# A change to a kernel

A Trainium2 kernel in Tile for eight cores. Each change is traced through the code before it is run; then its result is given, and at the end why.

## The inputs

From the reference program:

~~~python
D_MODEL = 1024
BATCH = 1
SEQ = 1024
DEPTH = 2
GRID_W = 64
CTX_LEN = 256
HEAD_DIM = 64
NA_HEADS = 6
NA_DIM = NA_HEADS * HEAD_DIM
NA_ROWS = 8
NA_COLS = 16
NA_QBLOCK = 16
NA_KSPAN = 32
HG_HEADS = 6
HG_DK = 64
HG_DV = 64
HG_DIM = HG_HEADS * HG_DV
HG_CHUNK = 64
CONV_DIM = 256
CONV_WIDTH = 3
MIX_DIM = NA_DIM + HG_DIM + CONV_DIM
N_EXPERTS = 16
EXPERT_DIM = 512
EC_CAPACITY_FACTOR = 2
ROPE_BASE = 10000.0
NORM_EPS = 1e-6
N_MOD = 6
kernel_name = 'hybrid_na_hgrn2_shortconv_ecmoe_dit'
_drawn_inputs = setup_float32
def setup_float32(seed: int = 0) -> dict:
    key = jax.random.key(0)
    ks = jax.random.split(key, 20)
    nrm = jax.random.normal
    d = D_MODEL
    in_cols = sum(_in_sizes())
    return {
        'x': nrm(ks[0], (BATCH, SEQ, d), jnp.float32),
        'c': nrm(ks[1], (BATCH, d), jnp.float32),
        'ctx': nrm(ks[2], (BATCH, CTX_LEN, d), jnp.float32),
        'c_ctx': nrm(ks[3], (d,), jnp.float32),
        'w_mod': nrm(ks[4], (DEPTH, d, N_MOD * d), jnp.float32) * (0.5 * d ** -0.5),
        'b_mod': 0.02 * nrm(ks[5], (DEPTH, N_MOD * d), jnp.float32),
        'norm1_w': 1.0 + 0.1 * nrm(ks[6], (DEPTH, d), jnp.float32),
        'w_in': nrm(ks[7], (DEPTH, d, in_cols), jnp.float32) * d ** -0.5,
        'na_q_norm': 1.0 + 0.1 * nrm(ks[8], (DEPTH, HEAD_DIM), jnp.float32),
        'na_k_norm': 1.0 + 0.1 * nrm(ks[9], (DEPTH, HEAD_DIM), jnp.float32),
        'na_rpb': 0.5 * nrm(ks[10], (DEPTH, NA_HEADS, 2 * NA_ROWS - 1, 2 * NA_COLS - 1), jnp.float32),
        'hg_lb_logits': nrm(ks[11], (2, DEPTH, HG_HEADS * HG_DK), jnp.float32),
        'hg_norm': 1.0 + 0.1 * nrm(ks[12], (DEPTH, HG_DV), jnp.float32),
        'conv_w': nrm(ks[13], (DEPTH, CONV_WIDTH, CONV_DIM), jnp.float32) * CONV_WIDTH ** -0.5,
        'w_out': nrm(ks[14], (DEPTH, MIX_DIM, d), jnp.float32) * MIX_DIM ** -0.5,
        'norm2_w': 1.0 + 0.1 * nrm(ks[15], (DEPTH, d), jnp.float32),
        'w_router': nrm(ks[16], (DEPTH, d, N_EXPERTS), jnp.float32) * d ** -0.5,
        'w_exp_gate': nrm(ks[17], (DEPTH, N_EXPERTS, d, EXPERT_DIM), jnp.float32) * d ** -0.5,
        'w_exp_up': nrm(ks[18], (DEPTH, N_EXPERTS, d, EXPERT_DIM), jnp.float32) * d ** -0.5,
        'w_exp_down': nrm(ks[19], (DEPTH, N_EXPERTS, EXPERT_DIM, d), jnp.float32) * EXPERT_DIM ** -0.5,
    }
def setup_float32(seed=0):
    import zlib
    import numpy as np
    out = dict(_drawn_inputs(seed))
    spreads = {}
    factors = {'ctx': 2.939, 'na_q_norm': 8.0, 'na_k_norm': 8.0, 'na_rpb': 6.267, 'hg_norm': 3.305}
    for name, (base, spread) in spreads.items():
        noise = np.random.default_rng([zlib.crc32(name.encode()), seed]).standard_normal(out[name].shape)
        drawn = base * np.exp(spread * noise) if base else spread * noise
        out[name] = jnp.asarray(drawn.astype(out[name].dtype))
    for name, factor in factors.items():
        out[name] = (out[name] * factor).astype(out[name].dtype)
    return out
def setup_inputs():
    return {k: jnp.asarray(v).astype(jnp.bfloat16) for k, v in setup_float32(0).items()}
~~~

## The kernel

This version passes the check below. Parts that the changes do not touch are left out, as marked.

~~~python
import numpy as np
import ml_dtypes
import concourse.bass as bass
from concourse import mybir
from concourse.libnrt import PhysicalAddress
from concourse.replica_groups import get_dma_mask_from_physical, logical_to_physical_core_id
BF = mybir.dt.bfloat16
F32 = mybir.dt.float32
AF = mybir.ActivationFunctionType
ALU = mybir.AluOpType
AX = mybir.AxisListType
G8 = [list(range(8))]
T, C, TC = 128, 32, 160
RB = 4
# ... lines 15 to 28 left out
def _tables():
# ... lines 30 to 32 left out
    for m in range(128):
        hb, i = divmod(m, 64)
        blk, j = divmod(i, 16)
        src = hb * 64 + (blk ^ 1) * 16 + j
# ... lines 37 to 40 left out
    same = (s[:, None] // 32) == (s[None, :] // 32)
# ... lines 42 to 54 left out
    for c in range(8):
# ... lines 56 to 72 left out
        for q in range(128):
            r, col = 2 * c + q // 64, q % 64
# ... lines 75 to 82 left out
def kernel(tc, ins, outs):
    nc = tc.nc
    V, S, Gp, PE = nc.vector, nc.scalar, nc.gpsimd, nc.tensor
    tabs = {k: nc.inline_tensor(v, name="tab_" + k) for k, v in _tables().items()}
    pid = nc.partition_id()
    kb = (0xFE40 >> (pid * 2)) % 4
    def exch(items):
        with tc.collective(replica_groups=G8, shared_outs=[it[0] for it in items], sems=len(items)) as cc:
            incs = []
            for sem, (o, i, kind, pat) in zip(cc.sems, items):
                incs.append(cc.remote_dma_broadcast_einops(o, i, remote_sem=sem, **{kind: pat}))
# ... lines 94 to 97 left out
    with es:
        cp = es.enter_context(tc.sbuf_pool(name="cp", bufs=1))
        wp = es.enter_context(tc.sbuf_pool(name="wp", bufs=1))
        xp = es.enter_context(tc.sbuf_pool(name="xp", bufs=1))
        ps = es.enter_context(tc.psum_pool(name="ps", bufs=1))
        def b1(shape=(128, 512), dt=F32):
            return ps.tile(list(shape), dt, name="b1", tag="b1", bufs=4)
        def b2(shape=(128, 1024), dt=F32):
            return ps.tile(list(shape), dt, name="b2", tag="b2", bufs=2)
        def pe_warm(n, src=None):
            pw = b1()[:] if src is None else b2()[:, 0:512]
            src = cbf if src is None else src
            for _ in range(n):
                PE.matmul(pw, lhsT=src[:, 0:128], rhs=src[:, 0:512], start=True, stop=True, skip_group_check=True)
# ... lines 112 to 118 left out
        wrb = cp.tile([128, 2, 8, 16], BF, name="wrb")
# ... lines 120 to 127 left out
        cb2 = cp.tile([128, 256], BF, name="cb2")
# ... lines 129 to 135 left out
        nhalf = cp.tile([128, 1], F32, name="nhalf")
# ... lines 137 to 143 left out
        zp = cp.tile([128, 2, 164], BF, name="zp")
# ... lines 145 to 153 left out
        iota, thr, flip = cb2[:, 0:128], cb2[:, 128:256], cbf[:, 512:640]
# ... lines 155 to 158 left out
        rp = nc.dram_tensor("rp", [2, 26, 6, 128], BF)
        mcd, mcs = [], []
        def sigmoid_(out, in_):
            S.activation(out, in_, AF.Tanh, scale=0.5)
            V.tensor_scalar(out, out, 0.5, 0.5, ALU.mult, ALU.add)
        def rstd_(out, in_, scale):
            V.tensor_scalar(out, in_, scale, 1e-6, ALU.mult, ALU.add)
            return Gp.tensor_tensor(out, out, nhalf[0:out.shape[0]].to_broadcast(list(out.shape)), ALU.pow)
        def load_mc(l, eng):
            mc = cp.tile([128, 2, 6, 8], F32, name="mc", tag="mc", bufs=2)
            for v in range(2):
                eng.dma_start(out=mc[:, v], in_=modd[l][v].rearrange("(s p k) -> p s k", s=6, k=8))
            mcs.append(mc)
        def ring(src, gate=None):
            w = wp.tile([128, 8, 384], BF, name="win", tag="win", bufs=RB)
            n = src.shape[2]
            if gate is not None:
                Gp.tensor_copy(w[0:1, 0, 0:1], gate)
            nc.sync.dma_start(out=w[:, :, 0:n], in_=src)
            return w
        def load_wm(l):
            v_ = ins["w_mod"][l].rearrange("(p k) n -> p k n", k=8)
            return [ring(v_[:, :, 384 * hf:384 * hf + 384]) for hf in range(2)]
        WORD = [1, 4, 5, 0, 2, 6, 3, 8, 9, 7]
        def load_win(l, gate=None, i0=0, i1=10, out=None):
# ... lines 184 to 190 stand in the diff
            return [(ring(v_[:, :, n0:n1]), n0, n1) for n0, n1 in ((0, 384), (384, 768), (768, 1024))]
        def adaln(l, wms, bm, mm):
            nc.scalar.dma_start(out=bm, in_=ins["b_mod"][l:l + 1, :].to_broadcast([2, 768]))
            pm = b2()
            for hf in range(2):
                for k in range(8):
                    PE.matmul(pm[0:2, 512 * hf:512 * hf + 384], lhsT=csil[:, :, k], rhs=wms[hf][:, k], start=(k == 0), stop=(k == 7), skip_group_check=True)
            V.tensor_tensor(mm.rearrange("p (h f) -> p h f", h=2), pm[0:2].rearrange("p (h f) -> p h f", h=2)[:, :, 0:384], bm.rearrange("p (h f) -> p h f", h=2), ALU.add)
            exch([(modd[l][:].rearrange("a (r n) -> a r n", r=8), mm, "repeat", "R a n -> S a R n")])
# ... lines 200 to 210 left out
        with ExitStack() as stk:
# ... lines 212 to 214 left out
            nc.sync.dma_start(out=cvec[:, 0], in_=ins["c"][0].rearrange("(p k) -> p k", k=8))
            nc.sync.dma_start(out=cvec[:, 1], in_=ins["c_ctx"][:].rearrange("(p k) -> p k", k=8))
            v_ = ins["w_mod"][0].rearrange("(p k) n -> p k n", k=8)
            wm0 = [ring(v_[:, :, 0:384])]
            nc.sync.dma_start(out=xb, in_=ins["x"][0])
            nc.sync.dma_start(out=xcb, in_=ins["ctx"][0])
            wm0.append(ring(v_[:, :, 384:768]))
            wins = {0: load_win(0, None, 0, 1)}
            nc.scalar.dma_start(out=bm0, in_=ins["b_mod"][0:1, :].to_broadcast([2, 768]))
            nc.scalar.dma_start(out=cf[:], in_=tabs["cf"][:])
            for n, nm in enumerate(("norm1_w", "norm2_w")):
                nc.scalar.dma_start(out=nw[:, :, n], in_=ins[nm][:].rearrange("l (p k) -> p l k", k=8))
            V.memset(warm[:], 0.0)
            V.memset(nhalf[:], -0.5)
# ... lines 229 to 231 left out
            S.activation(warm[:], warm[:], AF.Tanh)
            sigmoid_(csg[:], cvec[:])
            V.tensor_tensor(csil[:], csg[:], cvec[:], ALU.mult)
            for l in range(2):
                nc.scalar.dma_start(out=zt[6 * l:6 * l + 6].rearrange("h (r q) -> h r q", r=26)[:, 2:17, 48:79], in_=ins["na_rpb"][l])
            for n, nm in enumerate(("na_q_norm", "na_k_norm")):
                for hf in range(2):
                    nc.scalar.dma_start(out=qkw[64 * hf:64 * hf + 64, :, n], in_=ins[nm][:].rearrange("l d -> d l"))
            for z in (vbd, khat):
                Gp.memset(z[:], 0.0)
            for v in range(2):
                Gp.memset(aw3[v][:], 0.0)
            Gp.memset(rst[:], 1.0)
            Gp.memset(rst[:, 0::160], 0.0)
            Gp.memset(rst[:, 128::160], 0.0)
            Gp.memset(rst16[:], 1.0)
            Gp.memset(rst16[:, 0::16], 0.0)
# ... lines 249 to 260 left out
            V.tensor_tensor(mm0.rearrange("p (h f) -> p h f", h=2), pm[0:2].rearrange("p (h f) -> p h f", h=2)[:, :, 0:384], bm0.rearrange("p (h f) -> p h f", h=2), ALU.add)
            (sem,) = cc0.sems
            mo_ = modd[0][:].rearrange("a (r n) -> a r n", r=8)
            cc0.wait_inc(sem, cc0.remote_dma_broadcast_einops(mo_, mm0, remote_sem=sem, repeat="R a n -> S a R n"), acquire=[mo_])
            load_mc(0, nc.sync)
            load_win(0, None, 1, 2, wins[0])
            nc.sync.dma_start(out=cbf[:], in_=tabs["cbf"][:])
            nc.sync.dma_start(out=pcs[:], in_=tabs["pc"][bass.ds(pid, 1)].rearrange("a p f -> (a p) f"))
            load_win(0, None, 2, RB, wins[0])
            for z in (qbd, zp, zed):
                V.memset(z[:], 0.0)
            nc.scalar.dma_start(out=hgw2[:], in_=ins["hg_norm"][:].rearrange("l v -> (l v)").unsqueeze(0).to_broadcast([128, 128]))
            for l in range(2):
                for j in range(3):
                    nc.scalar.dma_start(out=cw_[:, l, j], in_=ins["conv_w"][l, j].rearrange("(b p) -> p b", p=128))
            for l in range(2):
                nc.scalar.dma_start(out=rp[l].rearrange("r h q -> h r q"), in_=zt[6 * l:6 * l + 6].rearrange("h (r q) -> h r q", r=26))
            for d_ in range(2):
                nc.gpsimd.dma_start(out=lg[:, d_], in_=ins["hg_lb_logits"][d_].rearrange("l (b p) -> p l b", p=128))
# ... lines 280 to 288 left out
        for l in range(2):
# ... lines 290 to 293 left out
            def router_w():
                V.tensor_copy(wrf[:], wrb[:, l])
                for v in range(1 if last else 2):
                    V.tensor_tensor(wrs[:, v], wrb[:, l], aco[:, 1, v].unsqueeze(2).to_broadcast([128, 8, 16]), ALU.mult)
            ts_ = cp.tile([128, 2, 16], F32, name="ts", tag="ts")
            def router_b():
                nv = 1 if last else 2
                tb = cp.tile([128, 8, 16], F32, name="tb", tag="tb")
                for v in range(nv):
                    V.tensor_tensor(tb[:], wrf[:], mc[:, v, 3].unsqueeze(2).to_broadcast([128, 8, 16]), ALU.mult)
                    V.tensor_reduce(ts_[:, v], tb[:].rearrange("p k e -> p e k"), AX.X, ALU.add)
            def router_bp():
                nv = 1 if last else 2
                plb = b1()
                PE.matmul(plb[:, 0:16 * nv], lhsT=nhalf[:].to_broadcast([128, 128]), rhs=ts_[:, 0:nv].rearrange("p v e -> p (v e)"), start=True, stop=True, skip_group_check=True)
                S.activation(brow[:, 0:nv], plb[:, 0:16 * nv].rearrange("p (v e) -> p v e", v=nv), AF.Copy, scale=-2.0)
            def router_x(v, np_, xt, xnb, xT):
                for kk in range(2):
# ... lines 312 to 315 left out
                    src = pt[:, 0:4 * np_].rearrange("p (k t) -> p k t", k=4)
                    if kk:
                        V.tensor_copy(dst, src)
                    else:
                        S.activation(dst, src, AF.Copy)
                        S.activation(xnb[:], xt[:], AF.Square, accum_out=rst2[0:np_, v:v + 1])
                return rstd_(rst2[0:np_, v:v + 1], rst2[0:np_, v:v + 1], 1.0 / 1024)
            def router_l(v, np_, xt, xnb, af, xT):
# ... lines 324 to 326 left out
                V.scalar_tensor_tensor(af[:], plg[0:np_, 0:16], rst2[0:np_, v:v + 1], brow[0:np_, v], ALU.mult, ALU.add)
                mxr = cp.tile([128, 2], F32, name="mxr", tag="mxr", bufs=2)
# ... lines 329 to 334 left out
            def layer_params():
              for n in range(2):
                for v in range(2):
                    V.scalar_tensor_tensor(aco[:, n, v], mc[:, v, 3 * n + 1], 1.0, nw[:, l, n], ALU.add, ALU.mult)
            def gate_row(pool, v, n, tag, bufs, eng):
                lo = 2048 + 3072 * n
                np_ = 32 if v else 128
                gr = pool.tile([np_, 1024], F32, name="gr%d" % v, tag=tag, bufs=bufs)
                eng.dma_start(out=gr[:], in_=modd[l][v:v + 1, lo:lo + 1024].to_broadcast([np_, 1024]))
                return gr
            rw, cosw, cw, hgw = rws, cosws, cw_[:, l], hgw2[:, 64 * l:64 * l + 64]
            ex, exd = [], []
            with tc.sbuf_pool(name="ap%d" % l, bufs=1, reuse_waits="tile") as ap:
                def load_toe(hfs, toe=None):
                    if toe is None:
                        toe = ap.tile([128, 60, 64], BF, name="toe", tag="toe")
                    for hf in hfs:
                        v_ = bass.AP(rp[:].tensor, l * 26 * 768, [[1, 64], [768, 26], [128, 6], [1, 64]])
                        nc.sync.dma_start(out=toe[64 * hf:64 * hf + 64].rearrange("p (j h) q -> p j h q", h=6), in_=v_[:, bass.ds(rel1 + (1 - hf), 10), :, :])
                    return toe
                def norm_T(xn, np_, col0, n, v, outs_):
                    for kk in range(2):
# ... lines 357 to 360 left out
                        for k4 in range(4):
                            k = kk * 4 + k4
                            src = pt[:, k4 * np_:(k4 + 1) * np_]
                            dst = outs_[:, k, col0:col0 + np_]
                            if kk:
                                V.tensor_scalar(dst, src, aco[:, n, v, k:k + 1], mc[:, v, 3 * n, k:k + 1], ALU.mult, ALU.add)
                            else:
                                S.activation(dst, src, AF.Identity, scale=aco[:, n, v, k:k + 1], bias=mc[:, v, 3 * n, k:k + 1])
                manual = tc.manual_schedule(engines={ET.SP, ET.Activation, ET.DVE, ET.Pool, ET.PE})
                kall = ap.tile([128, 3, 1024], BF, name="kall", tag="k6", bufs=2)
                kct = ap.tile([128, 3, 256], BF, name="kct")
                vall = ap.tile([128, 8, 384], BF, name="vall", tag="k6", bufs=2)
                vcd = nc.dram_tensor("vcd%d" % l, [256, 384], BF)
                laall = ap.tile([128, 8, 6, 2], F32, name="laall")
                kvall = [ap.tile([128, 8, 6, 64], BF, name="kva%d" % g_, tag="kva%d" % g_) for g_ in range(2)]
                zrcv = ap.tile([128, 8, 8], BF, name="zrcv")
                mo1 = modd[1][:].rearrange("a (r n) -> a r n", r=8)
                attn = tc.collective(replica_groups=G8, shared_outs=[laall[:].rearrange("p r d g -> p r (d g)"), kall[:], kct[:], vcd[:], vall[:], kvall[0][:].rearrange("p r d v -> p r (d v)"), kvall[1][:].rearrange("p r d v -> p r (d v)"), zrcv[:]] + ([] if last else [mo1]), sems=8 if last else 9)
                with ExitStack() as stk:
                    cc = stk.enter_context(attn)
                    stk.enter_context(manual)
                    sems = list(cc.sems)
                    def exch_(items):
                        for o, i, kind, pat in items:
                            sem = sems.pop(0)
                            inc = cc.remote_dma_broadcast_einops(o, i, remote_sem=sem, **{kind: pat})
                            cc.wait_inc(sem, inc, acquire=[o])
# ... lines 388 to 407 stand in the diff
                    if l == 0:
                        pe_warm(8, xb)
                    def pfeat(ci, out):
                        w = wins[l][ci]
                        for b in range(3):
                            for k in range(8):
                                PE.matmul(out[:, b * 160:(b + 1) * 160], lhsT=w[:, k, b * 128:(b + 1) * 128], rhs=hT[:, k, :], start=(k == 0), stop=(k == 7), skip_group_check=True)
                    def ptok(ci):
                        w = wins[l][ci]
                        pl, pc_ = b1(), b1()
                        for k in range(8):
                            PE.matmul(pl[:, 0:384], lhsT=hT[:, k, 0:128], rhs=w[:, k, :], start=(k == 0), stop=(k == 7))
                        for k in range(8):
                            PE.matmul(pc_[0:32, 0:384], lhsT=hT[:, k, 128:160], rhs=w[:, k, :], start=(k == 0), stop=(k == 7))
                        return pl, pc_
                    def f960(name):
                        return ap.tile([128, 960], F32, name=name, tag="f960", bufs=4)
                    def h960(name):
                        return ap.tile([128, 960], BF, name=name, tag="h960", bufs=2)
# ... lines 427 to 443 left out
                    def qk_proj(n, ci):
                        p = b1()
                        pfeat(ci, p)
                        S.activation(qkf[:, 2 * n], p[:, 0:480], AF.Copy)
                        S.activation(sq[:, 480 * n:480 * n + 480], p[:, 0:480], AF.Square)
                    def qk_rot(n):
# ... lines 450 to 453 left out
                        Gp.tensor_tensor(v3(qkf[:, 2 * n]), v3(qkf[:, 2 * n]), cosw[:, n].unsqueeze(1).to_broadcast([128, 3, 160]), ALU.mult)
                        V.tensor_tensor(v3(qkf[:, 2 * n + 1]), v3(prt[:, 0:480]), sinT.unsqueeze(1).to_broadcast([128, 3, 160]), ALU.mult)
                    def gates(d_):
                        h_ = slice(480 * d_, 480 * d_ + 480)
                        if l == 0:
                            V.tensor_scalar(sg[:, h_], sg[:, h_], 0.5, 0.5, ALU.mult, ALU.add)
                        else:
                            for i in range(3 * d_, 3 * d_ + 3):
                                V.tensor_scalar(sg[:, i * 160:(i + 1) * 160], sg[:, i * 160:(i + 1) * 160], omlb[:, i:i + 1], lb[:, i:i + 1], ALU.mult, ALU.add)
# ... lines 463 to 466 left out
                    S.activation(sg[:, 0:480], pz[:, 0:480], AF.Tanh, scale=0.5)
# ... lines 468 to 470 left out
                    S.activation(sg[:, 480:960], pz[:, 512:992], AF.Tanh, scale=0.5)
# ... lines 472 to 474 left out
                    V.tensor_tensor(qkf[:, 3], qkf[:, 3], qkf[:, 2], ALU.add)
# ... lines 476 to 478 left out
                    Gp.tensor_scalar(kk_[:], sg[:], -1.0, 1.0, ALU.mult, ALU.add)
                    V.tensor_tensor_scan(pp[:], rst[:], gl[:], 0.0, ALU.mult, ALU.add)
                    S.activation(rs[:, 1], rs[:, 1], AF.Exp, scale=-0.5)
# ... lines 482 to 486 left out
                    V.tensor_tensor(v6(xi)[:, 0:3, 0:128], tot[:, 0:3, 0:1].to_broadcast([128, 3, 128]), v6(pp)[:, 0:3, 0:128], ALU.subtract)
                    Gp.tensor_tensor(v6(xi)[:, 0:3, 128:160], tot[:, 0:3, 1:2].to_broadcast([128, 3, 32]), v6(pp)[:, 0:3, 128:160], ALU.subtract)
# ... lines 489 to 491 left out
                    Gp.tensor_copy(lam[:], tot)
                    kco = h960("kco")
                    for d_ in (1, 0):
                        h_ = slice(480 * d_, 480 * d_ + 480)
                        V.tensor_tensor(kco[:, h_], kbr[:, h_], kk_[:, h_], ALU.mult)
                    pl, pc_ = ptok(2)
                    S.activation(v_l[:], pl[:, 0:384], AF.Copy)
                    S.activation(v_c[:], pc_[0:32, 0:384], AF.Copy)
                    exch_([
# ... lines 501 to 506 stand in the diff
                    S.activation(rs[:, 0], rs[:, 0], AF.Exp, scale=-0.5)
                    pl, pc_ = ptok(6)
                    S.activation(i_l[:], pl[:, 0:384], AF.Copy)
                    S.activation(i_c[:], pc_[0:32, 0:384], AF.Copy)
                    ptl = b1((128, 6, 128), BF)
                    ptc = b1((32, 6, 128), BF)
                    for d_ in (3, 4, 5, 0, 1, 2):
                        PE.transpose(ptl[:, d_], kco[:, d_ * 160:d_ * 160 + 128], identb)
# ... lines 515 to 519 left out
                    S.activation(kc[:], ptc[0:32], AF.Copy)
                    V.tensor_tensor(qkf[:, 1], qkf[:, 1], qkf[:, 0], ALU.add)
                    summ = ap.tile([128, 2, 6, 64], BF, name="summ", tag="summ")
                    pkc = b2()
                    for g_, (kx, ix) in enumerate(((kl, i_l), (kc, i_c))):
                        for d_ in range(6):
                            for hh in range(2):
                                h = (d_ % 3) * 2 + hh
                                PE.matmul(pkc[64 * hh:64 * hh + 64, 512 * g_ + d_ * 64:512 * g_ + d_ * 64 + 64], lhsT=kx[:, d_, 64 * hh:64 * hh + 64], rhs=ix[:, h * 64:h * 64 + 64], start=True, stop=True, skip_group_check=True)
                    V.tensor_copy(summ[:, 0].rearrange("p d v -> p (d v)"), pkc[:, 0:384])
                    S.activation(summ[:, 1].rearrange("p d v -> p (d v)"), pkc[:, 512:896], AF.Copy)
                    exch_([
# ... lines 532 to 537 stand in the diff
                    ph = b1()
                    pfeat(3, ph)
                    S.activation(hq[:], ph[:, 0:480], AF.Copy, scale=0.125)
                    u_s = ap.tile([128, 2, 160], BF, name="u_s")
                    bg = ap.tile([128, 2, 160], BF, name="bg")
                    cps = []
                    def conv_proj():
                        pa, pb_ = b1(), b1()
# ... lines 546 to 553 stand in the diff
                    V.tensor_tensor(v8(xq, 0), v8(pp, 0), v8(ee, 0)[:, :, 0:1].to_broadcast([128, 60, 8]), ALU.subtract)
                    qe = h960("qe")
                    S.activation(qe[:], xq[:], AF.Exp)
                    kwin = ap.tile([128, 3, 640], BF, name="kwin")
                    vwin = ap.tile([128, 5, 384], BF, name="vwin")
                    Gp.tensor_copy(kwin[:], kall[:, :, bass.ds(kb * 128, 640)])
                    for c in range(4):
                        Gp.tensor_copy(vbd[32 * c:32 * c + 32, :, c], i_l[32 * c:32 * c + 32, :].rearrange("p (h v) -> p h v", h=6))
                    xc = xp.tile([128, 6, 4, 32], F32, name="xc", tag="wu1")
                    Gp.tensor_tensor(xc[:, 0:3], vc5(pp)[:, 0:3, 0:4, 31:32].to_broadcast([128, 3, 4, 32]), vc5(pp)[:, 0:3, 0:4], ALU.subtract)
                    Gp.tensor_tensor(xc[:, 3:6], vc5(ee)[:, 3:6, 0:4], vc5(ee)[:, 3:6, 0:4, 0:1].to_broadcast([128, 3, 4, 32]), ALU.subtract)
                    ct = ap.tile([128, 6, 8], F32, name="ct")
                    Gp.tensor_tensor(ct[:, :, 0:4], vc5(pp)[:, :, 0:4, 31], vc5(ee)[:, :, 0:4, 0], ALU.subtract)
                    Gp.tensor_copy(ct[:, 0:3, 4:8], vc5(ee)[:, 0:3, 0:4, 0])
                    Gp.tensor_tensor(ct[:, 3:6, 4:8], tot[:, 3:6, 0:1].to_broadcast([128, 3, 4]), vc5(pp)[:, 3:6, 0:4, 31], ALU.subtract)
                    ntg = 1 if last else 2
                    wl = ap.tile([128, 2, 6, 16], F32, name="wl", tag="sgm", bufs=2)
                    for d_, (pl_, pc2) in ((0, (8, 0)), (1, (0, 8))):
                        q3 = slice(3 * d_, 3 * d_ + 3)
                        for g_, pos in ((0, pl_), (1, pc2)):
                            for tg in range(ntg):
                                V.tensor_tensor(wl[:, tg, q3, pos:pos + 8], laall[:, :, q3, g_].rearrange("p r d -> p d r"), segm[:, tg, q3, pos:pos + 8], ALU.mult)
                    w2 = ap.tile([128, 2, 6, 16], F32, name="w2", tag="sgm", bufs=2)
                    nw_ = ntg * 96
                    f2 = lambda t_: t_[:].rearrange("p g d s -> p (g d s)")[:, 0:nw_]
                    V.tensor_tensor_scan(f2(w2), rst16[:, 0:nw_], f2(wl), 0.0, ALU.mult, ALU.add)
                    we = ap.tile([128, 2, 6, 16], F32, name="we", tag="Y")
                    for tg in range(ntg):
                        V.tensor_tensor(we[:, tg, 0:3], w2[:, tg, 0:3, 15:16].to_broadcast([128, 3, 16]), w2[:, tg, 0:3], ALU.subtract)
# ... lines 583 to 590 left out
                    def khat_part(d_):
# ... lines 592 to 595 left out
                        for b in range(4):
                            n = 8 * (b + 1) if d_ == 0 else 32 - 8 * b
                            dst = X[:, o_:o_ + 15 * n].rearrange("p (c s) -> p c s", s=n)
                            eng = Gp if (b == 1 if d_ == 0 else b == 2) else V
                            if d_ == 0:
                                ref = v32(ee, 0)[:, :, 8 * b:8 * b + 1].to_broadcast([128, 15, n])
                                eng.tensor_tensor(dst, ref, v32(pp, 0)[:, :, 0:n], ALU.subtract)
                                k0 = 0
                            else:
                                ref = v32(pp, 1)[:, :, 8 * b + 7:8 * b + 8].to_broadcast([128, 15, n])
                                eng.tensor_tensor(dst, v32(xi, 1)[:, :, 8 * b:32], ref, ALU.subtract)
                                k0 = 8 * b
                            regs.append((b, n, o_, k0))
                            o_ += 15 * n
                        return X, Y, regs
                    def khat_mul(d_, X, Y, regs):
                        for b, n, o_, k0 in regs:
                            eng = Gp if (b == 2 if d_ == 0 else b == 1) else V
# ... lines 614 to 620 left out
                    def na_a(h):
                        pr, hh = h // 2, h % 2
                        rr = slice(64 * hh, 64 * hh + 64)
                        sp = b2()
                        q_ = qkT[rr, pr, 0:128]
                        PE.matmul(sp[:, 0:512], lhsT=q_, rhs=kwin[rr, pr, 0:512], start=True, stop=False, skip_group_check=True)
                        PE.matmul(sp[:, 512:640], lhsT=q_, rhs=kwin[rr, pr, 512:640], start=True, stop=False, skip_group_check=True)
                        for lh, rh in ((flip, toe[:, h::6]), (identb, nam[:].rearrange("p (j q) -> p j q", q=64))):
                            for n0, n1 in ((0, 512), (512, 640)):
                                PE.matmul(sp[:, n0:n1], lhsT=lh, rhs=rh[:, n0 // 64:n1 // 64], start=False, stop=lh is identb, skip_group_check=True)
                        PE.matmul(sp[:, 640:896], lhsT=q_, rhs=kct[rr, pr], start=True, stop=True, skip_group_check=True)
                        sps[h] = sp
                    def na_r(h):
                        sp = sps[h]
                        nm = ap.tile([128, 1], F32, name="nm", tag="nm", bufs=3)
                        V.tensor_reduce(nm[:], sp[:, 0:896], AX.X, ALU.max)
                        V.tensor_scalar(nm[:], nm[:], -0.125, None, ALU.mult)
                        pb = ap.tile([128, 896], BF, name="pb", tag="pb", bufs=2)
                        S.activation(pb[:], sp[:, 0:896], AF.Exp, scale=0.125, bias=nm[:], accum_out=sums[:, h:h + 1])
                        pbs[h] = pb
                    pts = {}
                    def na_t(h, on_v):
# ... lines 643 to 646 left out
                        pt = ap.tile([128, 7, 128], BF, name="pt", tag="pt", bufs=2)
                        if on_v:
                            V.tensor_copy(pt[:], ptp[:])
                        else:
                            S.activation(pt[:], ptp[:], AF.Copy)
# ... lines 652 to 657 left out
                    CH = ((0, 4, 1, 5), (2, 4, 3, 5))
# ... lines 659 to 661 left out
                    def ctx_s():
# ... lines 663 to 665 left out
                        for n in range(8):
                            g_, i = n // 4, n % 4
                            h = CH[g_][i]
                            pr, hh = h // 2, h % 2
                            rr = slice(64 * hh, 64 * hh + 64)
                            PE.matmul(sp[32 * i:32 * i + 32, 256 * g_:256 * g_ + 256], lhsT=qkT[rr, pr, 128:160], rhs=kct[rr, pr], start=True, stop=True, skip_group_check=True, tile_position=(64 * hh, 32 * i))
                        nm = ap.tile([128, 2], F32, name="nmc", tag="nm", bufs=3)
# ... lines 673 to 676 left out
                        for g_ in range(2):
                            S.activation(pb[:, g_], sp[:, 256 * g_:256 * g_ + 256], AF.Exp, scale=0.125, bias=nm[:, g_:g_ + 1], accum_out=sm[:, g_:g_ + 1])
                        cpb[0] = pb, sm
                    def ctx_n():
# ... lines 681 to 684 left out
                        for g_ in range(2):
                            V.tensor_scalar(pb[:, g_], pb[:, g_], sm[:, g_:g_ + 1], None, ALU.mult)
# ... lines 687 to 692 left out
                    def ctx_p():
# ... lines 694 to 697 left out
                        for h in range(6):
                            g_ = 0 if h in CH[0] else 1
                            i = CH[g_].index(h)
                            for j in range(2):
                                PE.matmul(pco[0:32, h * 64:h * 64 + 64], lhsT=pt[:, 2 * g_ + j, 32 * i:32 * i + 32], rhs=vct[:, j, h * 64:h * 64 + 64], start=(j == 0), stop=(j == 1), skip_group_check=True)
                        V.tensor_copy(mixc[:, 0:384], pco[0:32, 0:384])
                    kv = ap.tile([128, 6, 4, 64], BF, name="kv", tag="k6", bufs=2)
                    ptb = ap.tile([128, 6, 2, 128], BF, name="ptb", tag="ptb")
                    def gm_(d2):
                        if d2 == 1:
                            return gmask.unsqueeze(2).to_broadcast([128, 2, 2, 128])
                        return gmask[:, d2 // 2:d2 // 2 + 1].unsqueeze(2).to_broadcast([128, 2, 2, 128])
# ... lines 710 to 719 left out
                    def wk_mul(tg, d_, gi, eng, tag="f960", bufs=4):
                        q3 = slice(3 * d_, 3 * d_ + 3)
                        plan = ((0, 8 if d_ == 0 else 0), (1, 0 if d_ == 0 else 8)) if tg == 0 else ((1, 0 if d_ == 0 else 8),)
                        g_, pos = plan[gi]
                        wk = ap.tile([128, 8, 3, 64], BF, name="wk", tag=tag, bufs=bufs)
                        eng.tensor_tensor(wk[:], kvall[g_][:, :, q3], wb[:, tg, q3, pos:pos + 8].rearrange("p d r -> p r d").unsqueeze(3).to_broadcast([128, 8, 3, 64]), ALU.mult)
# ... lines 726 to 728 left out
                        for r in range(8):
                            PE.matmul(out[:, d_ * 192:d_ * 192 + 192], lhsT=identb, rhs=wk[:, r].rearrange("p d v -> p (d v)"), start=(gi == 0 and r == 0), stop=(gi == n - 1 and r == 7), skip_group_check=True)
                    mm_ = f960("mm") if not last else None
                    mm_ = mm_ if last else mm_[0:2, 0:768]
                    def ada1(hf):
                        if last:
                            return
                        pm = b1()
# ... lines 737 to 771 stand in the diff
                        V.tensor_tensor(
                            qbd[r].rearrange("p d c b h t -> p (d c b) h t")[:, :, hh].rearrange("p (d q) t -> p d q t", d=2),
                            qe[r].rearrange("p (d q t) -> p d q t", d=2, t=8),
# ... lines 775 to 798 stand in the diff
                    kbl_ = h960("kbl")
                    kbl = kbl_[:, 0:768].rearrange("p (d t) -> p d t", d=6)
                    S.activation(kbl_[:, 0:768], xc[:].rearrange("p d c s -> p (d c s)"), AF.Exp)
                    ce = ap.tile([128, 6, 8], F32, name="ce")
                    S.activation(ce[:], ct[:], AF.Exp)
                    dch, pcl = ce[:, :, 0:4], ce[:, :, 4:8]
                    qin = ap.tile([128, 960], BF, name="qin")
                    S.activation(qin[:], xr[:], AF.Exp)
                    gla_scores(0)
                    na_t(2, False)
                    na_a(4)
# ... lines 810 to 812 left out
                    V.tensor_tensor(qin[:].rearrange("p (d f) -> p d f", d=2), qin[:].rearrange("p (d f) -> p d f", d=2), hq[:].unsqueeze(1).to_broadcast([128, 2, 480]), ALU.mult)
                    na_r(4)
                    ctx_n()
                    wk_mul(0, 0, 1, Gp if last else V)
# ... lines 817 to 821 left out
                    S.activation(klb[:], ptl[:], AF.Copy)
                    na_t(3, False)
                    na_a(5)
                    for d2 in range(3):
# ... lines 826 to 830 left out
                        S.activation(kv[:, 2 * d2:2 * d2 + 2].rearrange("p d c v -> p (d c v)"), pkv[:], AF.Copy)
                    gla_scores(2)
                    na_r(5)
                    ada1(1)
                    if not last:
# ... lines 836 to 842 left out
                        V.tensor_tensor(ptcc.rearrange("p (d q) t -> p d q t", d=2), pscc[0:32, 0:384].rearrange("p (d q t) -> p d q t", d=2, t=32), gmask[0:32, :, 0:32].unsqueeze(2).to_broadcast([32, 2, 6, 32]), ALU.mult)
                    qc = ap.tile([128, 6, 4, 32], BF, name="qc")
                    Gp.tensor_tensor(qc[:], qin[:].rearrange("p (d c s) -> p d c s", d=6, c=5)[:, :, 0:4], pcl.unsqueeze(3).to_broadcast([128, 6, 4, 32]), ALU.mult)
                    if not last:
                        wk_mul(1, 0, 0, Gp, "X", 1)
                        wk_mul(1, 1, 0, Gp, "k6", 2)
                    for e in range(2):
                        ex.append((xp.tile([128, 8, 512], BF, name="wg%d" % e, tag="wg%d" % e), xp.tile([128, 8, 512], BF, name="wu%d" % e, tag="wu%d" % e)))
                        for w, nm in zip(ex[e], ("w_exp_gate", "w_exp_up")):
                            Gp.tensor_copy(w[0:1, 0, 0:1], zrcv[0:1, 0, 0:1])
                            nc.sync.dma_start(out=w[:], in_=ins[nm][l, e].rearrange("(p k) n -> p k n", k=8))
# ... lines 854 to 863 left out
                    for d_ in range(2):
                        q3 = slice(3 * d_, 3 * d_ + 3)
                        od = (0, 1, 2, 3) if d_ == 0 else (3, 2, 1, 0)
                        Gp.tensor_copy(slb[:, q3, 0], kv[:, q3, od[0]])
                        for i in range(1, 3):
                            Gp.tensor_tensor(slb[:, q3, i], slb[:, q3, i - 1], dch[:, q3, od[i]:od[i] + 1].to_broadcast([128, 3, 64]), ALU.mult)
                            Gp.tensor_tensor(slb[:, q3, i], slb[:, q3, i], kv[:, q3, od[i]], ALU.add)
# ... lines 871 to 874 left out
                    V.tensor_copy(zed[:, 1:9], zrcv[:])
                    zsel = ap.tile([128, 3, 2, 4], BF, name="zsel")
                    V.tensor_copy(zsel[:], zed[:, bass.ds(pid, 3)].rearrange("p r (b i) -> p r b i", b=2))
                    for i, (col, sl_, e_) in enumerate(((0, 0, 1), (129, 2, 0), (130, 0, 3), (163, 2, 2))):
                        V.tensor_copy(zp[:, :, col], zsel[:, sl_, :, e_])
                    for b in range(2):
                        ya = ap.tile([128, 162], F32, name="ya", tag="ya", bufs=1)
                        V.tensor_scalar(ya[:], zp[:, b, 1:163], cw[:, 1, b:b + 1], None, ALU.mult)
                        V.scalar_tensor_tensor(ya[:], zp[:, b, 0:162], cw[:, 0, b:b + 1], ya[:], ALU.mult, ALU.add)
                        V.scalar_tensor_tensor(ya[:], zp[:, b, 2:164], cw[:, 2, b:b + 1], ya[:], ALU.mult, ALU.add)
                        V.tensor_tensor(mixT[:, 6 + b, 0:128], ya[:, 0:128], bg[:, b, 0:128], ALU.mult)
                        V.tensor_tensor(mixTc[:, 6 + b], ya[:, 130:162], bg[:, b, 128:160], ALU.mult)
# ... lines 887 to 889 left out
                    def gla_stats(np_, p):
                        y1 = ap.tile([128, 6, 64], F32, name="y1", tag="sgm", bufs=2)
# ... lines 892 to 991 left out
            with tc.sbuf_pool(name="ep%d" % l, bufs=1, reuse_waits="tile") as ap:
# ... lines 993 to 1002 left out
                with ExitStack() as stk:
# ... lines 1004 to 1006 left out
                    def exch_(o, i, kind, pat):
                        sem = sems.pop(0)
                        inc = cc.remote_dma_broadcast_einops(o, i, remote_sem=sem, **{kind: pat})
                        cc.wait_inc(sem, inc, acquire=[o])
# ... lines 1011 to 1030 left out
                        at = ap.tile([96, 128], BF, name="at", tag="at", bufs=2)
# ... lines 1032 to 1039 left out
                    def rank_j(row, aw, rk, e, j, nj, lt, on_pool=False):
                        col = aw[:, j, e:e + 1]
# ... lines 1042 to 1278 left out
                with ExitStack() as stk:
# ... lines 1280 to 1295 left out
                    for q, qs in enumerate(quarts):
                        for j2 in range(4):
# ... lines 1298 to 1301 left out
                            dst, src = ysnd[:, 2 * j2:2 * j2 + 2, qs], py[:].rearrange("p (j f) -> p j f", j=2)
# ... lines 1303 to 1363 left out
~~~

## The check

Each version is built for the chip and then run in the instruction-level simulator with its race detector on. The run must end, and the outputs must be finite and agree with the reference within bounds. A version can fail by a data race, a semaphore race, a deadlock, NaN or inf, wrong values, a read of memory that it has not written, or a refusal by the build. The simulator fills memory that was never written with NaN and refuses most reads of bytes that still belong to an earlier tile. Tile gives a tile its slot at its first write; tiles of one tag take their slots in the order in which the code first writes them, while other ready work may be reordered; a deadlock over slots is found when the kernel is built.

## Change 1, to the kernel above

~~~diff
--- before.py
+++ after.py
@@ -184,7 +184,7 @@
             v_ = ins["w_in"][l].rearrange("(p k) n -> p k n", k=8)
             out = {} if out is None else out
             for i, ci in list(enumerate(WORD))[i0:i1]:
-                out[ci] = ring(v_[:, :, ci * 384:(ci + 1) * 384], gate if i < RB else None)
+                out[ci] = ring(v_[:, :, ci * 384:(ci + 1) * 384], gate if i == i0 else None)
             return out
         def load_wo(l):
             v_ = ins["w_out"][l].rearrange("(b p) n -> p b n", p=128)
@@ -388,20 +388,13 @@
                     hT = ap.tile([128, 8, 160], BF, name="hT", tag="hT")
                     layer_params()
                     if l == 0:
+                        load_win(0, None, RB, RB + 3, wins[0])
                         nc.sync.dma_start(out=nam[:], in_=tabs["nam"][bass.ds(pid, 1)].rearrange("a p f -> (a p) f"))
-                    if l == 0:
                         bm_ = ap.tile([2, 768], BF, name="bm", tag="slb")
                         nc.sync.dma_start(out=bm_[:], in_=ins["b_mod"][1:2, :].to_broadcast([2, 768]))
                     toe = load_toe((0,) if l == 0 else (0, 1))
-                    if l == 0:
-                        load_win(0, None, RB, RB + 2, wins[0])
-                        load_toe((1,), toe)
-                        load_win(0, None, RB + 2, 10, wins[0])
-                    wos = load_wo(l)
-                    if l == 0:
-                        wm1 = load_wm(1)
-                        nc.sync.dma_start(out=cb2[:], in_=tabs["cb2"][:])
-                        nc.sync.dma_start(out=wrb[:].rearrange("p l k e -> p l (k e)"), in_=ins["w_router"][:].rearrange("l (p k) e -> p l (k e)", k=8))
+                    if l:
+                        wos = load_wo(l)
                     for v in (0, 1):
                         norm_T((xn0, xn0c)[v], (128, 32)[v], 128 * v, 0, v, hT)
                     setup_params(l)
@@ -501,6 +494,11 @@
                         (laall[:].rearrange("p r d g -> p r (d g)"), lam[:].rearrange("p d g -> p (d g)"), "repeat", "R p f -> S p R f"),
                         (kall[:], qkT[:, 3:6, 0:128], "repeat", "R p b t -> S p b (R t)"),
                         (kct[:], qkT[:, 3:6, 128:160], "repeat", "R p b t -> S p b (R t)"),
+                    ])
+                    if l == 0:
+                        Gp.tensor_copy(toe[64:65, 0, 0:1], nhalf[64:65])
+                        load_toe((1,), toe)
+                    exch_([
                         (vcd[:], v_c[:], "repeat", "R p f -> S (R p) f"),
                         (vall[:], v_l[:], "repeat", "R p f -> S p R f"),
                     ])
@@ -532,6 +530,12 @@
                         (kvall[0][:].rearrange("p r d v -> p r (d v)"), summ[:, 0].rearrange("p d v -> p (d v)"), "repeat", "R p f -> S p R f"),
                         (kvall[1][:].rearrange("p r d v -> p r (d v)"), summ[:, 1].rearrange("p d v -> p (d v)"), "repeat", "R p f -> S p R f"),
                     ])
+                    if l == 0:
+                        load_win(0, nhalf[0:1], RB + 3, 10, wins[0])
+                        wos = load_wo(l)
+                        wm1 = load_wm(1)
+                        nc.sync.dma_start(out=cb2[:], in_=tabs["cb2"][:])
+                        nc.sync.dma_start(out=wrb[:].rearrange("p l k e -> p l (k e)"), in_=ins["w_router"][:].rearrange("l (p k) e -> p l (k e)", k=8))
                     V.tensor_tensor(qkT[:, 0:3].rearrange("p b t -> p (b t)"), qkf[:, 1], rs[:, 0], ALU.mult)
                     V.tensor_tensor(ee[:, 0:480], pp[:, 0:480], gl[:, 0:480], ALU.subtract)
                     S.activation(ee[:, 480:960], xi[:, 480:960], AF.Copy)
@@ -546,8 +550,6 @@
                         pfeat(8, pa)
                         pfeat(9, pb_)
                         cps.extend((pa, pb_))
-                    if not last:
-                        conv_proj()
                     xq = f960("xq")
                     v8 = lambda t_, d_: t_[:, 480 * d_:480 * d_ + 480].rearrange("p (c s) -> p c s", s=8)
                     V.tensor_tensor(v8(xq, 1), v8(pp, 1)[:, :, 7:8].to_broadcast([128, 60, 8]), v8(xi, 1), ALU.subtract)
@@ -737,35 +739,45 @@
                         for k in range(8):
                             PE.matmul(pm[0:2, 0:384], lhsT=csil[:, :, k], rhs=wm1[hf][:, k], start=(k == 0), stop=(k == 7), skip_group_check=True)
                         V.tensor_tensor(mm_[:, 384 * hf:384 * hf + 384], pm[0:2, 0:384], bm_[:, 384 * hf:384 * hf + 384], ALU.add)
+                    def conv_block():
+                        S.activation(u_s[:].rearrange("p b t -> p (b t)"), cps[1][:, 160:480], AF.Copy)
+                        S.activation(bg[:].rearrange("p b t -> p (b t)"), cps[0][:, 0:320], AF.Copy)
+                        for b, src in ((0, cps[0][:, 320:480]), (1, cps[1][:, 0:160])):
+                            V.tensor_tensor(zp[:, b, 1:129], src[:, 0:128], u_s[:, b, 0:128], ALU.mult)
+                            V.tensor_tensor(zp[:, b, 131:163], src[:, 128:160], u_s[:, b, 128:160], ALU.mult)
+                        zs = ap.tile([128, 2, 4], BF, name="zs")
+                        for i, col in enumerate((1, 128, 131, 162)):
+                            V.tensor_copy(zs[:, :, i], zp[:, :, col])
+                        exch_([(zrcv[:], zs[:].rearrange("p b i -> p (b i)"), "repeat", "R p f -> S p R f")])
+                    gsil = []
+                    def gate_proj():
+                        pl, pc_ = ptok(7)
+                        for np_, p in ((128, pl), (32, pc_)) if not last else ((128, pl),):
+                            sgm = ap.tile([128, 384], F32, name="sgm", tag="sgm", bufs=2)
+                            S.activation(sgm[0:np_], p[0:np_, 0:384], AF.Tanh, scale=0.5)
+                            gs = ap.tile([128, 6, 64], F32, name="gs%d" % np_, tag="gs%d" % np_)
+                            gsil.append((gs, sgm, np_, p))
+                    def gate_mul():
+                        for gs, sgm, np_, p in gsil:
+                            V.scalar_tensor_tensor(sgm[0:np_], sgm[0:np_], 1.0, p[0:np_, 0:384], ALU.add, ALU.mult)
+                    def gate_norm():
+                        for gs, sgm, np_, p in gsil:
+                            Gp.tensor_tensor(gs[0:np_], sgm[0:np_].rearrange("p (h v) -> p h v", h=6), hgw[0:np_].unsqueeze(1).to_broadcast([np_, 6, 64]), ALU.mult)
+                        gsil[:] = [g_[0] for g_ in gsil]
                     na_a(0)
                     if last:
                         conv_proj()
+                    na_r(0)
+                    na_a(1)
                     if last:
-                        na_r(0)
-                    S.activation(u_s[:].rearrange("p b t -> p (b t)"), cps[1][:, 160:480], AF.Copy)
-                    S.activation(bg[:].rearrange("p b t -> p (b t)"), cps[0][:, 0:320], AF.Copy)
-                    if not last:
-                        na_r(0)
-                    na_a(1)
-                    for b, src in ((0, cps[0][:, 320:480]), (1, cps[1][:, 0:160])):
-                        V.tensor_tensor(zp[:, b, 1:129], src[:, 0:128], u_s[:, b, 0:128], ALU.mult)
-                        V.tensor_tensor(zp[:, b, 131:163], src[:, 128:160], u_s[:, b, 128:160], ALU.mult)
-                    zs = ap.tile([128, 2, 4], BF, name="zs")
-                    for i, col in enumerate((1, 128, 131, 162)):
-                        V.tensor_copy(zs[:, :, i], zp[:, :, col])
-                    exch_([(zrcv[:], zs[:].rearrange("p b i -> p (b i)"), "repeat", "R p f -> S p R f")])
+                        conv_block()
                     y1_ = khat_part(1)
                     na_r(1)
                     V.tensor_copy(vwin[:], vall[:, bass.ds(kb, 5), :])
                     S.activation(y1_[1][:], y1_[0][:], AF.Exp)
                     na_t(0, False)
-                    pl, pc_ = ptok(7)
-                    gsil = []
-                    for np_, p in ((128, pl), (32, pc_)) if not last else ((128, pl),):
-                        sgm = ap.tile([128, 384], F32, name="sgm", tag="sgm", bufs=2)
-                        S.activation(sgm[0:np_], p[0:np_, 0:384], AF.Tanh, scale=0.5)
-                        gs = ap.tile([128, 6, 64], F32, name="gs%d" % np_, tag="gs%d" % np_)
-                        gsil.append((gs, sgm, np_, p))
+                    if last:
+                        gate_proj()
                     khat_mul(1, *y1_)
                     for hh in range(2):
                         r = slice(64 * hh, 64 * hh + 64)
@@ -775,24 +787,30 @@
                             hq[r].rearrange("p (q t) -> p q t", t=8).unsqueeze(1).to_broadcast([64, 2, 60, 8]), ALU.mult)
                     if l == 0:
                         V.tensor_scalar(hgw2[:], hgw2[:], 0.5, None, ALU.mult)
-                    for gs, sgm, np_, p in gsil:
-                        V.scalar_tensor_tensor(sgm[0:np_], sgm[0:np_], 1.0, p[0:np_, 0:384], ALU.add, ALU.mult)
+                    if last:
+                        gate_mul()
                     y0_ = khat_part(0)
                     S.activation(y0_[1][:], y0_[0][:], AF.Exp)
                     na_a(2)
                     na_r(2)
                     na_p(0)
+                    if not last:
+                        conv_proj()
+                        conv_block()
                     xr = xp.tile([128, 960], F32, name="xr", tag="wg1")
                     Gp.tensor_tensor(v32(xr, 0), v32(pp, 0), v32(ee, 0)[:, :, 0:1].to_broadcast([128, 15, 32]), ALU.subtract)
                     Gp.tensor_tensor(v32(xr, 1), v32(pp, 1)[:, :, 31:32].to_broadcast([128, 15, 32]), v32(ee, 1), ALU.subtract)
                     na_t(1, False)
-                    for gs, sgm, np_, p in gsil:
-                        Gp.tensor_tensor(gs[0:np_], sgm[0:np_].rearrange("p (h v) -> p h v", h=6), hgw[0:np_].unsqueeze(1).to_broadcast([np_, 6, 64]), ALU.mult)
-                    gsil = [g_[0] for g_ in gsil]
+                    if last:
+                        gate_norm()
                     khat_mul(0, *y0_)
                     na_a(3)
                     na_r(3)
                     ctx_s()
+                    if not last:
+                        gate_proj()
+                        gate_mul()
+                        gate_norm()
                     ada1(0)
                     na_p(1)
                     wk_mul(0, 0, 0, Gp if last else V)
~~~

### Trace

1. The diff, hunk by hunk.
   - (a) `load_win`: the gate goes to the tile with `i == i0` only, not to all `i < RB`; tag "win", 4 slots.
   - (b) Layer 0 prologue: `load_win(0, None, RB, RB + 3, ...)` now precedes `nam`, `bm_` and the first half of `toe`. The second half, the other weights, `wos`, `wm1`, `cb2` and `wrb` leave this place; layer 1 keeps `wos`.
   - (c) First `exch_` list: split in two; between them, in layer 0, a Pool copy into `toe[64:65, 0, 0:1]` and `load_toe((1,), toe)`.
   - (d) After the `kvall` exchange, layer 0 issues `load_win(0, nhalf[0:1], RB + 3, 10, ...)`, `load_wo`, `load_wm(1)`, `cb2`, `wrb`.
   - (e) The early `conv_proj()` goes.
   - (f) `conv_block`, `gate_proj`, `gate_mul`, `gate_norm` become functions. Layer 1 calls them near the old places.
   - (g) Layer 0 calls conv after `na_p(0)`, and the gates after `ctx_s()`. PSUM tag "b1" (4), SBUF tag "sgm" (2).

2. Gate change: can a load lose its order? `ring` writes one element on Pool, then `nc.sync.dma_start` fills `w[:, :, 0:n]`, so the DMA waits for the copy (same tile, WAW). The remaining ungated loads stand behind it on the SP queue and carry their own slot waits. The gate is a delay only; each DMA overwrites the seeded element because `n` is 384. No data dependency is lost.

3. Ring by hand. Sequence for layer 0: two `wm0` tiles, then chunks by `WORD`: 1, 4, 5, 0 | 2, 6, 3 | 8, 9, 7, then three `wo` tiles, then two `wm1` tiles. The sequence before the change was 2, 6 | 3, 8, 9, 7, then `wo`, `wm1`: the same tile order. Tiles 2 to 5 of the tag are chunks 1, 4, 5, 0. Chunk 2 waits for one of these to be released, chunk 6 for another, chunk 3 for a third.

4. Can SP block in (b) on something that needs a later SP load? `nam`, `bm_` and `toe` half 0 now stand behind chunks 2, 6 and 3, so behind the projections of 1, 4 and 5. Those need `hT`, which comes from `norm_T` with `mc`, `aco`, and the identity in `cf`; all are loaded before the layer loop. `nam` and `toe` are read first in `na_a`, `bm_` in `ada1`, both later on PE and DVE than those projections. No cycle. `hT`, `layer_params` and `setup_params` read nothing visibly moved; the body of `setup_params` is left out.

5. Ring in (d). By the `kvall` exchange, PE has in its program the readers of 1, 4, 5, 0, 2 and 6 (`ptok(2)`, `ptok(6)` are printed; the others are before the kco work or left out, as their results `qkf`, `sg` are already used). So chunks 8, 9, 7 find three released slots. `wo[0]` waits for `pfeat(3)`, which follows at once. `wo[1]` and `wo[2]` wait for `conv_proj`, `wm1[0]` for `ptok(7)`. The PE order is `na_p(0)`, `conv_proj`, ..., `na_a(3)`, `ctx_s`, `gate_proj`, `ada1(0)`. So chunk 7 is released before `ada1(0)` asks for `wm1[0]`.

6. Is `wm1[1]` a deadlock? It is tile 17 with four slots, while three `wo` tiles and `wm1[0]` live. A strict rotation would give it `wo[0]`'s slot, whose readers come after `ada1(1)`; that would stop the earlier version as well, with the identical tile order. Slots are allocated from what is free, so it takes the one that `ada1(0)` frees, and `ada1(0)` precedes `ada1(1)` on PE. `cb2` and `wrb` then load behind it, as before.

7. The moved exchange and its semaphores. `sems.pop(0)` here follows the `shared_outs` order: laall, kall, kct, vcd, vall, kva0, kva1, zrcv, mo1. The split keeps lam, kall, kct, then vcd, vall; then both `kvall`; then `conv_block` pops the eighth; mo1 stays after `ada1(1)`. All eight cores run the same program. `zrcv` is read first by `Gp.tensor_copy(w[0:1, 0, 0:1], zrcv[0:1, 0, 0:1])` and `V.tensor_copy(zed[:, 1:9], zrcv[:])`, both after the call in both layers.

8. Could the sends stand on SP behind `wm1[1]`? If they did, the earlier version would have had `kall` behind `ada1(0)`, itself behind `na_a(0)` that needs `kall`; so no. Even so, `zrcv` would only wait for `ada1(0)`, which reads no `zrcv`.

9. The `toe` seed: `toe[64:65, 0, 0:1]` and `nhalf[64:65]` are both [1, 1], SBUF on both sides, F32 to BF by a Pool copy. `nhalf` was filled on all 128 partitions by `V.memset(nhalf[:], -0.5)`. The DMA then writes partitions 64 to 127 whole, 10 x 6 x 64 = 60 x 64 elements, covering the seed. `na_a(0)` reads `toe[:, h::6]` after both halves in program order, so the flip matmul waits for both. `rp` was written in the prologue. The same shape check closes `nhalf[0:1]` into `w[0:1, 0, 0:1]`.

10. PSUM tag "b1". Layer 0: `conv_proj` takes two banks, and `conv_block` is issued at once with all their readers (two activations, four multiplies). `gate_proj` takes two; Tanh and `gate_mul` follow at once. Formerly pa and pb_ stayed live over `na_a(0)` and the rest; now they live for less. Whether `na_p` holds a bank over heads is left out; with one held, 1 + 2 still leaves one for a transpose. Layer 1: `conv_proj`, `na_r(0)`, `na_a(1)`, `conv_block`; the readers are behind only `na_a(1)`, which takes a "b2" slot. No circular wait appears.

11. Tag "sgm" begins with `wl`, `w2`, then the `sgm` tiles, then `y1`. That order is unchanged, since both `gate_proj` calls come after `w2` and before `gla_stats`. `bm_` still precedes `slb` in tag "slb".

12. Values. `hgw2` is halved before `gate_norm` in both layers, as the V op stands before it. `zp` columns 1 to 128 and 131 to 162 come from `conv_block`, the four edge columns later. `gsil[:] = ...` changes the list in place, ahead of its late users. `hT` must live until `ptok(7)`; any other tile of tag "hT" is left out. Every name that the functions close over (`cps`, `u_s`, `bg`, `hgw`) exists at the call. `bg` is read only in the late conv. Readers of `cb2` and `wrb` between the old and the new load place would be a fault; `router_w` and `iota` uses are not printed there.

13. Weighing. No fault follows from the printed lines. The riskiest new access is the late `wm1` load behind chunk 7, which closes because `gate_proj()` stands before `ada1(0)` on PE; next is the seeded `toe`, closed by the whole-half DMA before `na_a(0)`. Remaining doubt lies in left-out tag sharing and early readers. The forecast is a pass.

Verdict before the run: it passes the check (chance of passing: 77 in 100).

### Result

The version passed the check.

## Why change 1 passed

A near version deadlocked:

~~~text
concourse.bass_interp.DeadlockException: Deadlock detected!
Tile win_611 (needed by I-612, InstDMACopy from kernel.py::177) is waiting for a slot of tag 'win' (without tag= or offset=, a tile's tag is its name) of pool 'wp' (bufs=4); all of that tag's slots are held by win_603, win_605, win_607, win_609.
If the tiles on a line above must be live at the same time, raise bufs= for their tag or give some of them another tag.
Core 0, ins I-614, InstDMACopy from kernel.py::177 deadlocked waiting for instruction I-612, InstDMACopy from kernel.py::177 to start in instruction I-614
[cut]
~~~

From that version to this one:

~~~diff
--- before.py
+++ after.py
@@ -808,10 +808,10 @@
                     na_r(3)
                     ctx_s()
-                    ada1(0)
-                    na_p(1)
                     if not last:
                         gate_proj()
                         gate_mul()
                         gate_norm()
+                    ada1(0)
+                    na_p(1)
                     wk_mul(0, 0, 0, Gp if last else V)
                     kbl_ = h960("kbl")
~~~

The easiest place to break is the four-slot tag "win" around `ada1(0)` in layer 0. From chunk 8 on, the ring fills in the order 8, 9, 7, three `wo` tiles, `wm1[0]`, `wm1[1]`. Chunks 3, 8 and 9 are released by `pfeat(3)` and `conv_proj()`, which makes room for the three `wo` tiles. `wm1[0]` then needs the slot of chunk 7, whose only printed reader is `ptok(7)` in `gate_proj()`. The passing version has `gate_proj()` before `ada1(0)`, so PE reaches that reader first.

The near version differs only in having `ada1(0)` and `na_p(1)` ahead of `gate_proj()`. There `ada1(0)` waits on PE for `wm1[0]`, while chunk 7 is released only by a matmul behind it. The message fits: `win_611` waits and all four slots are held by `win_603`, `win_605`, `win_607`, `win_609`. These are likely chunk 7 and the three `wo` tiles, with `win_611` as `wm1[0]`; I-614, waiting for I-612 to start, is likely the next load, `wm1[1]`.

The rule, from the code and the message: a tile takes a slot only when one is free, so an engine whose order `tc.manual_schedule` fixes must not meet that tile's reader before the reader that releases the slot. The near version ends as a deadlock, with no result for a chip.

The trace in hindsight. The forecast was right, and for the right cause. Step 5 decided it: "chunk 7 is released before `ada1(0)` asks for `wm1[0]`", the order whose reversal deadlocked the near version; step 13 named it as the riskiest access. One numeric slip: step 6 says "tile 17", counting from 1, while step 3's "Tiles 2 to 5" counts from 0. On step 3's count `wm1[1]` is tile 16; the conclusion stands. Step 4 is wrong that `mc`, `aco` and the identity are all loaded before the layer loop: `aco` is computed inside it, by `layer_params()` from `mc` and `nw`. That call stands ahead of `norm_T` and reads nothing that was moved, so step 4's conclusion holds. Step 10's "behind only `na_a(1)`" is wrong too: the readers in `conv_block` run on ScalarE and VectorE, where `na_r(0)` stands ahead of them. `na_r(0)` needs only `na_a(0)`, which is earlier on PE, so no circular wait follows.

Steps 5, 10 and 12 rested partly on left-out lines: readers of the early chunks, banks held by `na_p`, and users of `cb2`, `wrb` and tag "hT". The pass settles these doubts for the simulator. Step 8's inference about where sends queue was not tested by itself; the pass shows only that no cycle arose.

To carry over. When projections or weight loads are moved among tiles that share a ring tag, list the ring's fill order and, for each tile, the reader that frees its slot. Check that this reader precedes, on its engine, the first instruction that needs the new tile.
